# A change to a kernel

A Trainium2 kernel in Tile for eight cores. Each change is traced through the code before it is run; then its result is given, and at the end why.

## The inputs

From the reference program:

~~~python
D_MODEL = 1024
BATCH = 1
SEQ = 256
DEPTH = 2
CHUNK = 64
D_MIX = D_MODEL
D_MLSTM = D_MIX // 2
N_MLSTM_HEADS = 4
DH_MLSTM = D_MLSTM // N_MLSTM_HEADS
D_LRU = D_MIX - D_MLSTM
N_LRU_BLOCKS = 8
DB_LRU = D_LRU // N_LRU_BLOCKS
CONV_WIDTH = 4
LRU_C = 8.0
D_FF = 2816
N_EXPERTS = 8
TOP_K = 2
N_DENSE = (DEPTH + 1) // 2
N_MOE = DEPTH // 2
EPS = 1e-6
SPLITS = (D_MLSTM, 2 * D_MLSTM, 3 * D_MLSTM, 4 * D_MLSTM,
          4 * D_MLSTM + N_MLSTM_HEADS, 4 * D_MLSTM + 2 * N_MLSTM_HEADS,
          4 * D_MLSTM + 2 * N_MLSTM_HEADS + D_LRU)
D_IN = 4 * D_MLSTM + 2 * N_MLSTM_HEADS + 2 * D_LRU
kernel_name = 'hybrid_mlstm_rglru_moe_trunk'
~~~

The reference program's inputs, by name, type and shape, before any split over the cores:

~~~text
x: bfloat16 [1, 256, 1024]
c: bfloat16 [1, 1024]
w_ada: bfloat16 [2, 1024, 6144]
b_ada: bfloat16 [2, 6144]
g_norm_mix: bfloat16 [2, 1024]
g_norm_ffn: bfloat16 [2, 1024]
w_in: bfloat16 [2, 1024, 3080]
w_conv_qk: bfloat16 [2, 4, 1024]
b_conv_qk: bfloat16 [2, 1024]
b_gates: bfloat16 [2, 8]
w_conv_lru: bfloat16 [2, 4, 512]
b_conv_lru: bfloat16 [2, 512]
w_lru_a: bfloat16 [2, 8, 64, 64]
b_lru_a: bfloat16 [2, 512]
w_lru_x: bfloat16 [2, 8, 64, 64]
b_lru_x: bfloat16 [2, 512]
lru_lambda: bfloat16 [2, 512]
g_mix_out: bfloat16 [2, 1024]
w_out: bfloat16 [2, 1024, 1024]
w_ff_gate: bfloat16 [1, 1024, 2816]
w_ff_up: bfloat16 [1, 1024, 2816]
w_ff_down: bfloat16 [1, 2816, 1024]
w_router: bfloat16 [1, 1024, 8]
b_router: bfloat16 [1, 8]
w_exp_gate: bfloat16 [1, 8, 1024, 2816]
w_exp_up: bfloat16 [1, 8, 1024, 2816]
w_exp_down: bfloat16 [1, 8, 2816, 1024]
g_final: bfloat16 [1024]
~~~

## The kernel

This version passes the check below. Parts that the changes do not touch are left out, as marked.

~~~python
import math
import concourse.bass as bass
from concourse import mybir
BF = mybir.dt.bfloat16
F32 = mybir.dt.float32
AF = mybir.ActivationFunctionType
OP = mybir.AluOpType
AX = mybir.AxisListType
GROUPS = [list(range(8))]
ALL = ("core_a", "core_b", "hbm")
D = 1024
T = 256
FF = 2816
FFS = 352
EPS = 1e-6
NEG = -1e30
CAP = 96
SET6 = "natural_log_exp_and_others"
SET18 = "silu_and_others"
SETE = "exp_and_others"
SETQ = "sqrt_and_others"
FT = [(0, 128), (128, 128), (256, 96)]
# ... lines 23 to 44 left out
def kernel(tc, ins, outs):
    nc = tc.nc
    out = outs[0][0]
    V, S, P, G, SP = nc.vector, nc.scalar, nc.tensor, nc.gpsimd, nc.sync
# ... lines 49 to 59 left out
    with ExitStack() as es:
        cst = es.enter_context(tc.sbuf_pool(name="cst", bufs=1))
        wk = es.enter_context(tc.sbuf_pool(name="wk", bufs=1))
        big = es.enter_context(tc.sbuf_pool(name="big", bufs=33))
        pp = es.enter_context(tc.psum_pool(name="pp", bufs=8))
        def ps(shape, dt=F32):
            return pp.tile(shape, dt, name="ps", tag="ps")
        ET = mybir.EngineType
        es.enter_context(tc.manual_schedule(engines={ET.PE, ET.Activation, ET.DVE, ET.SP, ET.Pool}))
        def w2(shape, dt, name, bufs=None):
            tag = {"tg": "ri", "tu": "g2", "me": "sge", "fm": "u", "fb": "gl", "ig": "row", "fg": "row", "th": "sge", "fa": "row", "Bc": "row", "cr": "row", "Mr": "row", "mt": "row", "yo": "qx", "hsel": "Wt", "act0": "qk0", "act1": "qk1", "act2": "zp0"}.get(name, name)
            return wk.tile(shape, dt, name=name, tag=tag, bufs=bufs or (4 if tag == "row" else 2 if tag in ("qx", "ri", "sge", "g2", "mact", "selt") else 1))
        ident_src = cst.tile([128, 128], BF, name="onesb")
        onesb = ident_src
        prowA = cst.tile([16, 128], BF, name="prowA")
        prowA2 = cst.tile([10, 128], BF, name="prowA2")
        V.memset(prowA[:], 0.0)
        prow = cst.tile([40, 128], BF, name="prow")
        V.memset(prow[:], 0.0)
        def ld(dst, src, eng=None):
            return (eng or SP).dma_start(out=dst, in_=src)
        def after(d, gate):
            tc.add_manual_dep(d.ins, gate.ins.name, mybir.DependencyInfo(mybir.DependencyClass.Sync, mybir.DependencyReason.DATA), reason="gate")
            return d
        xmsg0 = cst.tile([128, 286], BF, name="xmsg0")
        xin = cst.tile([128, 2, 128], BF, name="xin")
        prowC = cst.tile([8, 128], BF, name="prowC")
# ... lines 87 to 91 left out
        adaA = big.tile([128, 2, 8, 128], BF, name="adaA", tag="s4k")
# ... lines 93 to 98 left out
        def load_ada(lst, l, n, base, i0, i1):
            for i in range(i0, i1):
                t = big.tile([128, 8, 256], BF, name=f"ada{l}_{i}", tag="s4k")
                ld(t[:], ins["w_ada"][l][:, bass.ds(sp_pid * n + (base + 256 * i), 256)].rearrange("(k p) f -> p k f", p=128))
                lst.append(t)
        wins, wouts = [], []
        def alloc_layer_in(l):
            wa = big.tile([128, 8, 256], BF, name=f"wina{l}", tag="s4k")
            wb = big.tile([128, 8, 194], BF, name=f"winb{l}", tag="s4k")
            wk_ = cst.tile([128, 8, 128], BF, name=f"wink{l}")
            wins.append((wa, wb, wk_))
        def load_layer_in(l, part, gate=None):
            src = ins["w_in"][l].rearrange("(k p) f -> p k f", p=128)
            wa, wb, wk_ = wins[l]
            if part == 0:
                g = [ld(wb[:, :, 0:128], src[:, :, bass.ds(sp_h * 128 + 1024, 128)]),
                     ld(wb[:, :, 128:192], src[:, :, bass.ds(sp_pid * 64 + 1536, 64)])]
            else:
                g = [ld(wa[:, :, 0:64], src[:, :, bass.ds(sp_pid * 64 + 2056, 64)]),
                     ld(wa[:, :, 64:128], src[:, :, bass.ds(sp_pid * 64 + 2568, 64)]),
                     ld(wa[:, :, 128:256], src[:, :, bass.ds(sp_h * 128, 128)]),
                     ld(wk_[:], src[:, :, bass.ds(sp_h * 128 + 512, 128)])]
            if gate is not None:
                after(g[0], gate)
        def load_layer_out(l):
            wo = cst.tile([128, 8, 128], BF, name=f"wout{l}")
            ld(wo[0:64], ins["w_out"][l, 0:512, :].rearrange("(r i) f -> i r f", i=64))
            ld(wo[64:128], ins["w_out"][l, 512:1024, :].rearrange("(r i) f -> i r f", i=64))
            wouts.append(wo)
        bgr = cst.tile([1, 16], BF, name="bgr")
# ... lines 129 to 132 left out
        onesf = cst.tile([128, 128], F32, name="onesf")
        V.memset(onesf[:], 1.0)
        identf = cst.tile([128, 128], F32, name="identf")
        G.affine_select(out=identf[:], in_=onesf[:], pattern=[[-1, 128]], compare_op=OP.is_equal, fill=0.0, base=0, channel_multiplier=1)
        identb = cst.tile([128, 128], BF, name="identb")
        G.affine_select(out=identb[:], in_=onesb[:], pattern=[[-1, 128]], compare_op=OP.is_equal, fill=0.0, base=0, channel_multiplier=1)
        cq = ins["w_conv_qk"].rearrange("l j f -> (l j) f")
        wlru = cst.tile([64, 2, 128], BF, name="wlru")
        ghm = cst.tile([1, 2, 64], BF, name="ghm")
        brr = cst.tile([1, 8], BF, name="brr")
        gfr = cst.tile([1, 128], BF, name="gfr")
# ... lines 144 to 154 left out
        def load_gu(dst, nm, gate=None):
            for k0, k1 in ((0, 5), (5, 8)):
                t = big.tile([128, k1 - k0, FFS], BF, name=f"{nm}{k0}", tag="s4k")
                d = ld(t[:], ins[nm][0].rearrange("(k p) f -> p k f", p=128)[:, k0:k1])
                if gate is not None and k0 == 0:
                    after(d, gate)
                dst += [t[:, k - k0, :] for k in range(k0, k1)]
        def load_ffn_rest(gate):
            load_gu(wfu, "w_ff_up", gate)
            for i0, i1 in ((0, 2), (2, 3)):
                t = big.tile([128, i1 - i0, D], BF, name=f"wfd{i0}", tag="s4k")
                for i in range(i0, i1):
                    o, n = FT[i]
                    ld(t[0:n, i - i0, :], ins["w_ff_down"][0, o:o + n, :])
                    wfd.append(t[:, i - i0, :])
        weg, weu, wed = [], [], []
        nexp = [0]
        def load_exp(n, gate=None):
            first = gate is not None
            for _ in range(n):
# ... lines 175 to 179 left out
                if w < 2:
                    wt, nm = ((weg, "w_exp_gate"), (weu, "w_exp_up"))[w]
                    t = big.tile([128, 8, 256], BF, name=f"{nm}{j}", tag="s4k")
                    wt.append(t)
                    d = ld(t[:], ins[nm][0, 0, :, 256 * j:256 * j + 256].rearrange("(k p) f -> p k f", p=128))
                else:
                    t = big.tile([128, 2, D], BF, name=f"wed{j}", tag="s4k")
# ... lines 187 to 191 left out
        upb = cst.tile([128, 128], BF, name="upb")
        G.affine_select(out=upb[:], in_=onesb[:], pattern=[[1, 128]], compare_op=OP.is_gt, fill=0.0, base=0, channel_multiplier=-1)
        maskp = cst.tile([128, 128], BF, name="maskp")
        V.memset(maskp[:], 0.0)
        G.affine_select(out=maskp[:], in_=maskp[:], pattern=[[1, 128]], compare_op=OP.is_ge, fill=-NEG, base=0, channel_multiplier=-1)
        zer = cst.tile([128, 1], F32, name="zer")
        V.memset(zer[:], 0.0)
        upf = cst.tile([128, 128], F32, name="upf")
        G.affine_select(out=upf[:], in_=onesf[:], pattern=[[1, 128]], compare_op=OP.is_ge, fill=0.0, base=0, channel_multiplier=-1)
        iota = cst.tile([128, CAP], BF, name="iota")
        G.iota(iota[:], pattern=[[1, CAP]], base=0, channel_multiplier=0, allow_small_or_imprecise_dtypes=True)
        qtr = cst.tile([128, 1], F32, name="qtr")
        V.memset(qtr[:], 0.25)
        epst = cst.tile([128, 1], F32, name="epst")
        V.memset(epst[:], EPS)
        bgc = cst.tile([1, 2, 194], BF, name="bgc")
        V.memset(bgc[:], 0.0)
        dyn = cst.tile([128, 1], F32, name="dyn")
# ... lines 210 to 212 left out
        condb = cst.tile([128, 8], BF, name="condb")
        S.activation(condb[:], pt[:, 0:8], AF.Silu)
        S.preload_act_table_set(SET6)
        parA = cst.tile([128, 16], F32, name="parA")
        def warm(n):
            pd = ps([128, T])
            for _ in range(n):
                P.matmul(pd[:, 0:T], lhsT=onesb[:], rhs=identf[:].bitcast(BF), start=True, stop=True)
        def allgather(dst, src, pat="R p f -> S p R f"):
            dst, src = (ap if ap.dtype == F32 else ap.bitcast(F32) for ap in (dst, src))
            with tc.collective(replica_groups=GROUPS, shared_outs=[dst], sems=1) as cc:
                n = cc.remote_dma_broadcast_einops(dst, src, remote_sem=cc.sems[0], repeat=pat)
                cc.wait_inc(cc.sems[0], n, acquire=[dst])
        def alltoall(dst, src, pat="R p S f -> S p R f"):
            with tc.collective(replica_groups=GROUPS, shared_outs=[dst], sems=1) as cc:
                n = cc.remote_dma_broadcast_einops(dst, src, remote_sem=cc.sems[0], rearrange=pat)
                cc.wait_inc(cc.sems[0], n, acquire=[dst])
        warm(8)
        own = cst.tile([128, 12], F32, name="own")
        def gemv(cols, pm):
            for i, w in enumerate(cols):
                for k in range(8):
                    P.matmul(pm[:, i:i + 1], lhsT=w[:, k, :], rhs=condb[:, k:k + 1], start=(k == 0), stop=(k == 7))
        mod0 = cst.tile([128, 48], F32, name="mod0")
        mod1 = cst.tile([128, 48], F32, name="mod1")
        def pick(l, c0, c1):
            m = (mod0, mod1)[l]
            V.tensor_copy(own[:, 6 * l + c0:6 * l + c1], m[:, 8 * c0:8 * c1].rearrange("p (c j) -> p c j", j=8)[:, :, bass.ds(v_pid, 1)].rearrange("p c j -> p (c j)"))
        Gs = cst.tile([128, 4], F32, name="Gs")
        def mkG(l, f):
            V.scalar_tensor_tensor(Gs[:, 2 * l + f:2 * l + f + 1], own[:, 6 * l + 3 * f + 1:6 * l + 3 * f + 2], 1.0, parA[:, 12 + 2 * f + l:13 + 2 * f + l], op0=OP.add, op1=OP.mult)
        m2 = cst.tile([128, 6], F32, name="m2")
        xT = cst.tile([128, T], F32, name="xT")
# ... lines 246 to 248 left out
        V.tensor_copy(xT[:], px[:].rearrange("p a t -> p (a t)"))
        sq0 = w2([128, T], BF, "sq")
        S.activation(sq0[:], xT[:], AF.Square)
        pt = ps([128, 32], BF)
        P.transpose(pt[:, 0:16], prowA[0:16, :], identb[0:16, 0:16])
# ... lines 254 to 259 left out
        def send_x(gi):
            w = (286, 274, 262)[gi]
            msg = xmsg0 if gi == 0 else w2([128, w], BF, "xmsg")
            if gi:
                sq = w2([128, T], BF, "sq")
                S.activation(sq[:], xT[:], AF.Square)
            else:
                sq = sq0
            V.tensor_scalar(msg[:, 0:256], xT[:], Gs[:, gi:gi + 1], None, op0=OP.mult)
            pq = ps([128, 2])
            for a in range(2):
                P.matmul(pq[:, a:a + 1], lhsT=sq[:, 128 * a:128 * a + 128], rhs=onesb[:, 0:1], start=True, stop=True)
            c = (0, 3, 6)[gi]
            V.tensor_copy(msg[:, 256:258], own[:, c:c + 1].to_broadcast([128, 2]))
# ... lines 274 to 276 left out
            ev = wk.tile([128, 8, w], BF, name="xev", tag="ev", bufs=2)
# ... lines 278 to 283 left out
        par = cst.tile([128, 40], F32, name="par")
        V.tensor_copy(par[:], pt[:, 0:40])
        sp_t = cst.tile([64, 2], F32, name="sp_t")
        S.activation(sp_t[:], par[0:64, 34:36], AF.Abs)
        S.activation(sp_t[:], sp_t[:], AF.Exp, scale=-1.0)
        S.activation(sp_t[:], sp_t[:], AF.Ln, bias=1.0)
        mxl = cst.tile([64, 2], F32, name="mxl")
        V.tensor_scalar(mxl[:], par[0:64, 34:36], -1.0, 0.0, op0=OP.mult, op1=OP.max)
        cs8 = cst.tile([64, 2], F32, name="cs8")
        V.tensor_tensor(cs8[:], mxl[:], sp_t[:], op=OP.add)
        V.tensor_scalar(cs8[:], cs8[:], -4.0, None, op0=OP.mult)
        nbl = cst.tile([128, 2], F32, name="nbl")
        V.tensor_scalar(nbl[:], par[:, 30:32], 0.5, None, op0=OP.mult)
        hgl = cst.tile([128, 2], F32, name="hgl")
        V.tensor_scalar(hgl[64:128, :], par[64:128, 36:38], 0.5, None, op0=OP.mult)
        wsum = cst.tile([128, 6], F32, name="wsum")
        V.tensor_reduce(wsum[:, 0:4], par[:, 0:16].rearrange("p (g j) -> p g j", j=4), axis=AX.X, op=OP.add)
        V.tensor_reduce(wsum[0:64, 4:6], par[0:64, 20:28].rearrange("p (g j) -> p g j", j=4), axis=AX.X, op=OP.add)
        def diags(l, E):
            dg = cst.tile([128, 2, 4, 128], BF, name="dg")
            dgl = cst.tile([64, 4, 64], BF, name="dgl")
            for j in range(4):
                c = 20 + 4 * l + j
                E.tensor_scalar(dgl[:, j, :], identb[0:64, 0:64], par[0:64, c:c + 1], None, op0=OP.mult)
            for gi in range(2):
                for j in range(4):
                    c = 8 * gi + 4 * l + j
                    E.tensor_scalar(dg[:, gi, j, :], identb[:], par[:, c:c + 1], None, op0=OP.mult)
            return dg, dgl
        ghb = cst.tile([128, 2, 64], F32, name="ghb")
        gfb = cst.tile([128, 128], F32, name="gfb")
        def late_rows():
            pg = ps([128, 128])
            P.matmul(pg[:, 0:128], lhsT=onesb[0:1, :], rhs=ghm[:].rearrange("p l f -> p (l f)"), start=True, stop=True)
            V.tensor_scalar(ghb[:].rearrange("p l f -> p (l f)"), pg[:, 0:128], 0.5, None, op0=OP.mult)
        def late_rows2():
            pg = ps([128, 128])
            P.matmul(pg[:, 0:128], lhsT=onesb[0:1, :], rhs=gfr[:], start=True, stop=True)
            V.tensor_copy(gfb[:], pg[:, 0:128])
        def pick_gates(ev, l):
            wb = wins[l][1]
            V.tensor_copy(wb[:, :, 192:193], ev[:, :, bass.ds(v_h + (262 + 8 * l), 1)])
            V.tensor_copy(wb[:, :, 193:194], ev[:, :, bass.ds(v_h + (266 + 8 * l), 1)])
        def rstd_ln(parts, n, name):
            ss = w2([128, 2], F32, name + "ss")
            g = V.tensor_reduce(ss[:], parts.rearrange("p r a -> p a r"), axis=AX.X, op=OP.add)
            lnv = w2([128, 2], F32, name + "ln")
            S.activation(lnv[:], ss[:], AF.Ln, scale=1.0 / n, bias=epst[:])
            return lnv, g
        def rstd_exp(lnv, name):
            rs = w2([128, 2], F32, name + "rs")
            S.activation(rs[:], lnv[:], AF.Exp, scale=-0.5)
            return rs
        def bcast_rows(col):
            pb = ps([128, T])
            for a in range(2):
                P.matmul(pb[:, 128 * a:128 * a + 128], lhsT=col[:, a:a + 1].to_broadcast([128, 128]), rhs=identf[:], start=True, stop=True)
            return pb
        def vo_shift(l, lhs):
            pr = ps([128, 194])
            for k in range(8):
                P.matmul(pr[:, 0:194], lhsT=lhs(k).to_broadcast([128, 128]), rhs=wins[l][1][:, k, :], start=(k == 0), stop=False)
            P.matmul(pr[:, 0:194], lhsT=onesb[0:1, :], rhs=bgc[:, l, :], start=False, stop=True)
            shv = w2([128, 194], F32, "shv")
            S.activation(shv[:], pr[:, 0:194], AF.Copy)
            return shv
        def mixer(l, ev, dgs, first=False, shv=None):
# ... lines 351 to 358 left out
            NT = T + 1
            pvo = []
            def z_vo(a):
                p = ps([128, 194])
                for k in range(8):
                    P.matmul(p[:, 0:194], lhsT=ev[:, k, 128 * a:128 * a + 128], rhs=wb[:, k, :], start=(k == 0), stop=(k == 7))
                pvo.append(p)
            z_vo(0)
            pb = bcast_rows(lnv)
            rb = w2([128, T], F32, "rb")
            S.activation(rb[:], pb[:, 0:T], AF.Exp, scale=-0.5)
            rs = rstd_exp(lnv, "nrm")
            z_vo(1)
# ... lines 372 to 377 left out
            S.activation(fa[:], gif[:, 1, :], AF.Abs)
            S.activation(fa[:], fa[:], AF.Exp, scale=-1.0)
            S.activation(fa[:], fa[:], AF.Ln, bias=1.0)
            S.preload_act_table_set(SETE)
# ... lines 382 to 392 left out
            V.tensor_scalar(zl[:, 0:3], sc[0:64, 2:3].to_broadcast([64, 3]), -1.0, None, op0=OP.mult)
            gl = w2([128, T], F32, "gl")
            V.tensor_tensor(gl[64:128, :], px[64:128, 0:T], rb[64:128, :], op=OP.mult)
            V.scalar_tensor_tensor(cb[0:64, 2:3], sc[0:64, 2:3], wsum[0:64, 4 + l:5 + l], par[0:64, 28 + l:29 + l], op0=OP.mult, op1=OP.add)
            pz, zps, pcvs, ths, qk = [], [], [], [], []
            def z_qk(gi):
                pq = ps([128, NT])
                for k in range(8):
                    P.matmul(pq[:, 0:NT], lhsT=(wk_[:, k, :] if gi else wa[:, k, 128:256]), rhs=ev[:, k, 0:NT], start=(k == 0), stop=(k == 7))
                pz.append(pq)
            def zp_qk(gi):
                V.tensor_copy(sc[:, gi:gi + 1], pz[gi][:, T:NT])
                zp = w2([128, 3 + T], BF, f"zp{gi}")
                V.tensor_tensor(zp[:, 3:3 + T], pz[gi][:, 0:T], rb[:], op=OP.mult)
                V.tensor_scalar(zp[:, 0:3], sc[:, gi:gi + 1].to_broadcast([128, 3]), -1.0, None, op0=OP.mult)
                V.scalar_tensor_tensor(cb[:, gi:gi + 1], sc[:, gi:gi + 1], wsum[:, 2 * gi + l:2 * gi + l + 1], par[:, 16 + 2 * gi + l:17 + 2 * gi + l], op0=OP.mult, op1=OP.add)
                V.tensor_scalar(cbh[:, gi:gi + 1], cb[:, gi:gi + 1], 0.5, None, op0=OP.mult)
                zps.append(zp)
            def conv_qk(gi):
                pcv = ps([128, T])
                for j in range(4):
                    P.matmul(pcv[:, 0:T], lhsT=dg[:, gi, j, :], rhs=zps[gi][:, j:j + T], start=(j == 0), stop=(j == 3))
                th = w2([128, T], F32, "th")
                S.activation(th[:], pcv[:, 0:T], AF.Tanh, scale=0.5, bias=cbh[:, gi:gi + 1])
                pcvs.append(pcv)
                ths.append(th)
            def silu_qk():
                qxs = []
                for gi in range(2):
                    qx = w2([128, T], F32, "qx")
                    V.tensor_scalar(qx[:], pcvs[gi][:, 0:T], cb[:, gi:gi + 1], None, op0=OP.add)
                    qxs.append(qx)
                for gi in range(2):
                    qt = w2([128, T], BF, f"qk{gi}")
                    V.scalar_tensor_tensor(qt[:], ths[gi][:], 1.0, qxs[gi][:], op0=OP.add, op1=OP.mult)
                    qk.append(qt)
# ... lines 429 to 433 left out
            S.activation(xcb[:], pcl[:, 0:T], AF.Identity, bias=cb[0:64, 2:3])
            glb = w2([128, T], F32, "glb")
            G.tensor_scalar(glb[64:128, :], gl[64:128, :], sc[64:128, 2:3], None, op0=OP.add)
            kk = math.sqrt(2.0 / math.pi)
            g2 = w2([128, T], F32, "g2")
            S.activation(g2[64:128, :], gl[64:128, :], AF.Square, bias=sc[64:128, 2:3])
            G.tensor_scalar(g2[64:128, :], g2[64:128, :], 0.044715 * kk, kk, op0=OP.mult, op1=OP.add)
            G.tensor_tensor(g2[64:128, :], g2[64:128, :], glb[64:128, :], op=OP.mult)
            so = w2([128, 2, 64], F32, "so")
            zp_qk(0)
# ... lines 444 to 457 left out
            for a in range(2):
                V.scalar_tensor_tensor(v1[:, a, 0:128], pvo[a][:, 0:128], rs[:, a:a + 1], shv[:, 0:128], op0=OP.mult, op1=OP.add)
            S.activation(so[:], so[:], AF.Tanh, scale=0.5)
            zp_qk(1)
            pri = ps([128, T])
            P.matmul(pri[:, 0:T], lhsT=wlru[:, l, :], rhs=xcb[:], start=True, stop=True)
            ri = w2([128, T], F32, "ri")
            S.activation(ri[:], pri[:, 0:T], AF.Tanh, scale=0.5, bias=nbl[:, l:l + 1])
            pC = bcast_rows(cc)
            Mr = w2([128, 384], F32, "Mrep")
# ... lines 468 to 472 left out
            aa = w2([64, T], F32, "aa")
            S.activation(aa[:], ri[0:64, :], AF.Exp, scale=cs8[:, l:l + 1], bias=cs8[:, l:l + 1])
            a2 = w2([64, T], F32, "a2")
            G.tensor_scalar(a2[:], aa[:], 0.9999999, None, op0=OP.min)
            G.tensor_tensor(a2[:], a2[:], aa[:], op=OP.mult)
            S.activation(g2[64:128, :], g2[64:128, :], AF.Tanh)
            G.tensor_scalar(g2[64:128, :], g2[64:128, :], 1.0, None, op0=OP.add)
            G.tensor_tensor(g2[64:128, :], g2[64:128, :], glb[64:128, :], op=OP.mult)
            silu_qk()
            pcol = ps([128, 2])
# ... lines 483 to 490 left out
            Wt = w2([128, 384], F32, "Wt")
            S.activation(Wt[:, 0:256], Mr[:, 0:256], AF.Exp, scale=-1.0, bias=cc_[:, 0:1])
            S.activation(Wt[:, 256:384], Mr[:, 256:384], AF.Exp, scale=-1.0, bias=cc_[:, 1:2])
            S.preload_act_table_set(SET6)
            S.activation(emn[:], emn[:], AF.Exp, scale=-1.0)
            Pt = w2([128, 384], BF, "Pt")
            V.tensor_tensor(Pt[:], pS[:, 0:384], Wt[:], op=OP.mult)
            u = w2([64, T], F32, "u")
            V.scalar_tensor_tensor(u[:], ri[64:128, :], 1.0, xc[:], op0=OP.add, op1=OP.mult)
            if first:
                late_rows()
            S.activation(a2[:], a2[:], AF.Ln, scale=-0.25, bias=qtr[0:64, :])
            S.activation(a2[:], a2[:], AF.Exp, scale=0.5)
            pv = ps([128, 2, 129])
            P.matmul(pv[:, 0, :], lhsT=Pt[:, 0:128], rhs=v1[:, 0, :], start=True, stop=True)
# ... lines 506 to 517 left out
            ssm = w2([128, 2], F32, "ssm")
            junk = w2([128, 128], F32, "junk")
            for a in range(2):
                S.activation(junk[:], pv[:, a, 0:128], AF.Square, accum_out=ssm[:, a:a + 1])
            V.tensor_tensor(u[:], u[:], a2[:], op=OP.mult)
            hs = w2([64, T], F32, "hs")
            V.tensor_tensor_scan(hs[:], aa[:], u[:], 0.0, op0=OP.mult, op1=OP.add)
            V.scalar_tensor_tensor(ssm[:], dn[:], 1e-36, ssm[:], op0=OP.max, op1=OP.add)
            S.activation(ssm[:], ssm[:], AF.Ln, scale=1.0 / 128)
            S.activation(ssm[:], ssm[:], AF.Exp, scale=-0.5)
            V.scalar_tensor_tensor(g2[64:128, :], g2[64:128, :], 0.5, hs[:], op0=OP.mult, op1=OP.mult)
            sl = w2([128, T], BF, "sl")
            S.activation(sl[64:128, :], g2[64:128, :], AF.Square)
            msg = w2([128, 268], BF, "mmsg")
            hm = w2([128, 2, 64], BF, "hm")
# ... lines 533 to 540 left out
            V.tensor_scalar(msg[64:128, 0:256], g2[64:128, :], par[64:128, 36 + l:37 + l], None, op0=OP.mult)
            S.activation(msg[0:64, 0:256], pt_[:].rearrange("p a t -> p (a t)"), AF.Copy)
            if first:
                V.tensor_tensor(msg[:, 260:268].bitcast(F32), pm2[0][:, 0:4], parA2[:, 0:4], op=OP.add)
# ... lines 545 to 548 left out
        def finish_mixer(l, msg, mid):
            w = 268 if l == 0 else 260
            ev = wk.tile([128, 8, w], BF, name="mev", tag="ev", bufs=2)
# ... lines 552 to 566 left out
            warm(8)
            fb = w2([128, T], F32, "fb")
            S.activation(fb[:], pb[:, 0:T], AF.Copy, scale=own[:, 6 * l + 2:6 * l + 3])
            V.scalar_tensor_tensor(xT[:], pm[:, 0:T], own[:, 6 * l + 2:6 * l + 3], xT[:], op0=OP.mult, op1=OP.add)
            t = w2([128, T], F32, "fm")
            V.tensor_tensor(t[:], pl[:, 0:T], fb[:], op=OP.mult)
            V.tensor_tensor(xT[:], xT[:], t[:], op=OP.add)
            return gate
# ... lines 575 to 590 left out
        parA2 = cst.tile([128, 10], F32, name="parA2")
        def rest_gemv(part):
            if part == 0:
                pt = ps([128, 10], BF)
                P.transpose(pt[:, 0:10], prowA2[:, :], identb[0:10, 0:10])
                V.tensor_copy(parA2[:], pt[:, 0:10])
            pm = ps([128, 6])
            gemv([t[:, :, 128 * i:128 * i + 128] for t in (adaC if part else adaB) for i in range(2)], pm)
            return pm
        msg, sent = mixer(0, ev, dgs, first=True)
        load_ffn_rest(sent)
        def mid0():
            alloc_layer_in(1)
            pick_gates(ev, 1)
            late_rows2()
            warm(11)
# ... lines 607 to 617 left out
        bff = cst.tile([128, 6], F32, name="bff")
        NT = T + 1
        for i, (o, n) in enumerate(FT):
            pgu = []
            for gi, wt in enumerate((wfg, wfu)):
# ... lines 623 to 626 left out
                if i == 0 and gi == 0:
                    pb = bcast_rows(lnv)
                    S.activation(rb[:], pb[:, 0:T], AF.Exp, scale=-0.5)
                    S.preload_act_table_set(SET18)
            tg = w2([128, T], F32, "tg")
# ... lines 632 to 641 left out
        fmsg = cst.tile([128, 8, T], BF, name="fmsg", tag="am")
        pds = {}
        def down(c, i):
            o, n = FT[i]
            if i == 0:
                pds[c] = ps([128, T])
            P.matmul(pds[c][:, 0:T], lhsT=wfd[i][0:n, 128 * c:128 * c + 128], rhs=act[i][0:n, :], start=(i == 0), stop=(i == 2))
# ... lines 649 to 651 left out
        for c in range(8):
            for i in range(2 if c < 6 else 0, 3):
                down(c, i)
            if c % 2:
                sent = S.activation(fmsg[:, c, :], pds[c][:, 0:T], AF.Copy)
            else:
                V.tensor_copy(fmsg[:, c, :], pds[c][:, 0:T])
        fev = cst.tile([128, 8, T], BF, name="fev", tag="ae")
# ... lines 660 to 666 left out
        shb = cst.tile([128, 8], BF, name="shb")
# ... lines 668 to 677 left out
        wrf = cst.tile([128, 8], F32, name="wrf")
        V.tensor_copy(wrf[:], xmsg0[:, 278:286])
        msg, sent = mixer(1, ev, dgs, shv=shv1)
        load_exp(3, sent)
        pqr = []
        def mid1():
            pq = ps([128, 26])
            P.matmul(pq[:, 18:26], lhsT=own[:, 9:10].to_broadcast([128, 128]), rhs=wrf[:], start=True, stop=True)
            pqr.append(pq)
            warm(10)
        finish_mixer(1, msg, mid1)
        em = cst.tile([128, 308], BF, name="em")
        xg = wk.tile([128, T], F32, name="xg", tag="gl")
        sq = w2([128, T], BF, "sq")
        S.activation(sq[:], xT[:], AF.Square)
        V.tensor_scalar(xg[:], xT[:], Gs[:, 3:4], None, op0=OP.mult)
        ptk = ps([128, 2, 128])
        for a in range(2):
            P.transpose(ptk[:, a, :], xg[:, 128 * a:128 * a + 128], identf[:])
        pq = pqr[0]
        for a in range(2):
            P.matmul(pq[:, a:a + 1], lhsT=sq[:, 128 * a:128 * a + 128], rhs=onesb[:, 0:1], start=True, stop=True)
            P.matmul(pq[:, 2 + 8 * a:10 + 8 * a], lhsT=xg[:, 128 * a:128 * a + 128], rhs=wrf[:], start=True, stop=True)
        S.activation(em[:, 0:256], ptk[:].rearrange("p a t -> p (a t)"), AF.Copy)
        S.preload_act_table_set(SETQ)
        sent = V.tensor_copy(em[:, 256:308].bitcast(F32), pq[:, 0:26])
        eev = wk.tile([128, 8, 308], BF, name="eev", tag="ev", bufs=2)
        allgather(eev[:], em[:])
        load_exp(33, sent)
        xtok = wk.tile([128, 2, 128], F32, name="xtok", tag="xc")
        ptk = ps([128, 2, 128])
        for a in range(2):
            P.transpose(ptk[:, a, :], xT[:, 128 * a:128 * a + 128], identf[:])
        V.tensor_copy(xtok[:], ptk[:])
        pl = ps([128, 136])
        P.matmul(pl[:, 0:8], lhsT=onesb[0:1, :], rhs=brr[:], start=True, stop=True)
        P.matmul(pl[:, 8:136], lhsT=mod1[:, 47:48].to_broadcast([128, 128]), rhs=identf[:], start=True, stop=True)
        gt7 = cst.tile([128, 128], F32, name="gt7")
        brb = cst.tile([128, 8], F32, name="brb")
        V.tensor_copy(brb[:], pl[:, 0:8])
        V.tensor_copy(gt7[:], pl[:, 8:136])
        warm(29)
        lgb = cst.tile([128, 8], F32, name="lgb")
        st = eev[:, :, 256:308].bitcast(F32)
        red = cst.tile([128, 26], F32, name="red")
        stt = st.rearrange("p r c -> p c r")
        V.tensor_reduce(red[:, 0:2], stt[:, 0:2, :], axis=AX.X, op=OP.add)
        rms = cst.tile([128, 2], F32, name="rms")
        S.activation(rms[:], red[:, 0:2], AF.Sqrt, scale=1.0 / D, bias=epst[:])
        S.preload_act_table_set(SET18)
        V.tensor_reduce(red[:, 2:26], stt[:, 2:26, :], axis=AX.X, op=OP.add)
        V.tensor_tensor(lgb[:], red[:, 18:26], brb[:], op=OP.add)
        lg = cst.tile([128, 2, 8], F32, name="lg")
        mx = cst.tile([128, 2, 8], F32, name="mx")
        rs2 = cst.tile([128, 2], F32, name="rs2")
        for a in range(2):
            V.scalar_tensor_tensor(lg[:, a, :], lgb[:], rms[:, a:a + 1], red[:, 2 + 8 * a:10 + 8 * a], op0=OP.mult, op1=OP.add)
        for a in range(2):
            V.max(mx[:, a, :], lg[:, a, :])
        own_l = lg[:, :, bass.ds(v_pid, 1)].rearrange("p a o -> p (a o)")
        maskb2 = cst.tile([128, 2], BF, name="maskb2")
        V.tensor_tensor(maskb2[:], own_l, mx[:, :, 1], op=OP.is_ge)
        V.reciprocal(rs2[:], rms[:])
        mask = cst.tile([128, 2], F32, name="mask")
        V.tensor_tensor(mask[:], own_l, mx[:, :, 1], op=OP.is_ge)
        mrs = cst.tile([128, 2], F32, name="mrs")
        V.tensor_tensor(mrs[:], mask[:], rs2[:], op=OP.mult)
        ppos = ps([128, 3])
        P.matmul(ppos[:, 0:1], lhsT=upb[:], rhs=maskb2[:, 0:1], start=True, stop=True)
        P.matmul(ppos[:, 1:2], lhsT=upb[:], rhs=maskb2[:, 1:2], start=True, stop=False)
        P.matmul(ppos[:, 1:2], lhsT=onesb[:], rhs=maskb2[:, 0:1], start=False, stop=True)
        P.matmul(ppos[0:1, 2:3], lhsT=maskb2[:, 0:1], rhs=onesb[:, 0:1], start=True, stop=False)
        P.matmul(ppos[0:1, 2:3], lhsT=maskb2[:, 1:2], rhs=onesb[:, 0:1], start=False, stop=True)
        warm(4)
        pos = cst.tile([128, 2], F32, name="pos")
        cnt = cst.tile([1, 1], mybir.dt.int32, name="cnt")
        gate = cst.tile([128, 2], F32, name="gate")
        ymsg = cst.tile([128, 8, 2, 128], BF, name="ymsg", tag="am")
        acts = wk.tile([128, 22, CAP], BF, name="acts", tag="ev", bufs=2)
        def moe_pass(base):
            if base:
                posb = w2([128, 2], F32, "posb")
                V.tensor_scalar(posb[:], pos[:], -float(base), None, op0=OP.add)
            else:
                posb = ppos
            sel = w2([128, 2, CAP], BF, "sel")
            selg = w2([128, 2, CAP], BF, "selg")
            for a in range(2):
                V.tensor_scalar(sel[:, a, :], iota[:], posb[:, a:a + 1], mrs[:, a:a + 1], op0=OP.is_equal, op1=OP.mult)
            if not base:
                gd = cst.tile([128, 2], F32, name="gd")
                V.scalar_tensor_tensor(gd[:], own_l, 2.0, mx[:, :, 0], op0=OP.mult, op1=OP.subtract)
                V.tensor_tensor(gd[:], gd[:], mx[:, :, 1], op=OP.subtract)
                V.tensor_tensor(gd[:], gd[:], rs2[:], op=OP.mult)
            hsel = w2([128, 8, CAP], BF, "hsel")
            for c0, c1 in ((0, 4), (4, 6), (6, 8)):
                pge = ps([128, c1 - c0, CAP])
                for j in range(c0, c1):
                    for a in range(2):
                        P.matmul(pge[:, j - c0, :], lhsT=eev[:, j, 128 * a:128 * a + 128], rhs=sel[:, a, :], start=(a == 0), stop=(a == 1))
                if c0 == 4:
                    for j in range(2):
                        S.activation(hsel[:, 4 + j, :], pge[:, j, :], AF.Identity, bias=mod1[:, 28 + j:29 + j])
                else:
                    for k in range(c0, c1, 2):
                        V.tensor_tensor(hsel[:, k:k + 2, :], pge[:, k - c0:k - c0 + 2, :], mod1[:, 24 + k:26 + k, None].to_broadcast([128, 2, CAP]), op=OP.add)
            if not base:
                S.activation(gd[:], gd[:], AF.Tanh, scale=0.5)
                V.tensor_copy(cnt[:], ppos[0:1, 2:3])
                V.tensor_copy(pos[:], ppos[:, 0:2])
                posb = pos
                V.tensor_scalar(gate[:], gd[:], 1.0, 0.5, op0=OP.add, op1=OP.mult)
                V.tensor_tensor(gate[:], gate[:], mask[:], op=OP.mult)
            for a in range(2):
                V.tensor_scalar(selg[:, a, :], iota[:], posb[:, a:a + 1], gate[:, a:a + 1], op0=OP.is_equal, op1=OP.mult)
            selT = w2([CAP, 2, 128], BF, "selT")
            yT = [ps([128, CAP]) for _ in range(4)]
            def down4(j):
                for m in range(2):
                    for c in range(4):
                        P.matmul(yT[c][:, 0:CAP], lhsT=wed[j][:, m, 128 * c:128 * c + 128], rhs=acts[:, 2 * j + m, :], start=(j == 0 and m == 0), stop=(j == 10 and m == 1))
            for j in range(11):
                pg = ps([128, 2, 2, CAP])
                for gi, wt in enumerate((weg, weu)):
                    for m in range(2):
                        for k in range(8):
                            P.matmul(pg[:, gi, m, :], lhsT=wt[j][:, k, 128 * m:128 * m + 128], rhs=hsel[:, k, :], start=(k == 0), stop=(k == 7))
                e = w2([128, 2, CAP], F32, "me")
                S.activation(e[:], pg[:, 0], AF.Silu)
                V.tensor_tensor(acts[:, 2 * j:2 * j + 2, :], pg[:, 1], e[:], op=OP.mult)
                if j:
                    down4(j - 1)
                if j == 2:
                    psT = ps([CAP, 2, 128], BF)
                    for a in range(2):
                        P.transpose(psT[:, a, :], selg[:, a, :], identb[:])
                    V.tensor_copy(selT[:], psT[:])
            ysT = w2([128, 8, CAP], BF, "ysT", bufs=1)
            ysS = w2([CAP, 8, 128], BF, "ys", bufs=1)
            def cp(c, dst, src, sc=None):
                if c % 2:
                    S.activation(dst, src, AF.Copy, **({} if sc is None else {"scale": sc}))
                elif sc is None:
                    V.tensor_copy(dst, src)
                else:
                    V.tensor_scalar(dst, src, sc, None, op0=OP.mult)
            def gtf(c):
                return mod1[:, 40 + c:41 + c]
            def last(c, inner={}):
                p = ps([128, CAP])
                for i in range(22):
                    if i in inner:
                        inner[i]()
                    if c == 4 and i == 20:
                        down4(10)
                        for q in range(4):
                            cp(q, ysT[:, q, :], yT[q][:, 0:CAP], gtf(q))
                    P.matmul(p[:, 0:CAP], lhsT=wed[i // 2][:, i % 2, 128 * c:128 * c + 128], rhs=acts[:, i, :], start=(i == 0), stop=(i == 21))
                yT.append(p)
                cp(c, ysT[:, c, :], p[:, 0:CAP], gtf(c))
            def turn(c0, c1):
                p = ps([CAP, c1 - c0, 128], BF)
                for c in range(c0, c1):
                    P.transpose(p[:, c - c0, :], ysT[:, c, :], identb[:])
                cp(c1 // 2, ysS[:, c0:c1, :], p[:])
            def scatter(c, on=None):
                p = ps([128, 2, 128])
                for a in range(2):
                    P.matmul(p[:, a, :], lhsT=selT[:, a, :], rhs=ysS[:, c, :], start=True, stop=True)
                if base:
                    V.tensor_tensor(ymsg[:, c], p[:], ymsg[:, c], op=OP.add)
                else:
                    cp(c if on is None else on, ymsg[:, c], p[:])
            last(4)
            last(5, {9: lambda: turn(0, 2), 13: lambda: turn(2, 4)})
            scatter(0)
            scatter(1)
            last(6, {0: lambda: scatter(2), 4: lambda: scatter(3), 8: lambda: turn(4, 6), 21: lambda: scatter(4)})
            p = ps([CAP, 128])
            for i in range(22):
                P.matmul(p[:, 0:128], lhsT=acts[:, i, :], rhs=wed[i // 2][:, i % 2, 896:1024], start=(i == 0), stop=(i == 21))
                if i == 1:
                    scatter(5)
                if i == 9:
                    turn(6, 7)
                if i == 16:
                    scatter(6, 1)
            V.tensor_tensor(ysS[:, 7, :], p[:, 0:128], gt7[0:CAP, :], op=OP.mult)
            for a in range(2):
                p = ps([128, 128])
                P.matmul(p[:], lhsT=selT[:, a, :], rhs=ysS[:, 7, :], start=True, stop=True)
                if base:
                    V.tensor_tensor(ymsg[:, 7, a, :], p[:], ymsg[:, 7, a, :], op=OP.add)
                else:
                    cp(a, ymsg[:, 7, a, :], p[:])
        moe_pass(0)
        cv = nc.values_load(cnt[0:1, 0:1], min_val=0, max_val=256)
        with tc.If(cv > CAP, preferred_fallthrough_block=True):
            moe_pass(CAP)
            moe_pass(2 * CAP)
        yev = cst.tile([128, 8, 256], BF, name="yev", tag="ae")
        alltoall(yev[:], ymsg[:].rearrange("p s a f -> p s (a f)"))
        S.preload_act_table_set(SETQ)
        ysum = wk.tile([128, 2, 128], F32, name="ysum", tag="gl")
        xf = wk.tile([128, 2, 128], F32, name="xf", tag="u")
        xp = wk.tile([128, 128], F32, name="xp", tag="glb")
        om = cst.tile([128, 260], BF, name="om")
        ssf = om[:, 256:260].bitcast(F32)
        for r in range(4, 8):
            G.tensor_tensor(xp[:], yev[:, r, 128:256], xtok[:, 1, :] if r == 4 else xp[:], op=OP.add)
        V.tensor_reduce(ysum[:, 0, :], yev[:, :, 0:128].rearrange("p r f -> p f r"), axis=AX.X, op=OP.add)
        V.tensor_tensor(xf[:, 0, :], ysum[:, 0, :], xtok[:, 0, :], op=OP.add)
        V.tensor_reduce(ysum[:, 1, :], yev[:, 0:4, 128:256].rearrange("p r f -> p f r"), axis=AX.X, op=OP.add)
        G.tensor_tensor(om[:, 0:128], xf[:, 0, :], gfb[:], op=OP.mult)
        V.tensor_tensor(xf[:, 1, :], ysum[:, 1, :], xp[:], op=OP.add)
        V.tensor_tensor(om[:, 128:256], xf[:, 1, :], gfb[:], op=OP.mult)
        for a in range(2):
            junk = w2([128, 128], F32, ("junk", "fb")[a])
            S.activation(junk[:], xf[:, a, :], AF.Square, accum_out=ssf[:, a:a + 1])
        oev = wk.tile([128, 8, 260], BF, name="oev", tag="ev", bufs=2)
        allgather(oev[:], om[:])
        ssr = w2([128, 2], F32, "oss")
        V.tensor_reduce(ssr[:], oev[:, :, 256:260].bitcast(F32).rearrange("p r a -> p a r"), axis=AX.X, op=OP.add)
        rsf = w2([128, 2], F32, "ors")
        S.activation(rsf[:], ssr[:], AF.Sqrt, scale=1.0 / D, bias=epst[:])
        V.reciprocal(rsf[:], rsf[:])
        osb = cst.tile([128, 2, D], BF, name="osb", tag="am")
        for a in range(2):
            for q in range(2):
                src = oev[:, 4 * q:4 * q + 4, 128 * a:128 * a + 128]
                dst = osb[:, a, 512 * q:512 * q + 512].rearrange("p (r f) -> p r f", r=4)
                if a == q == 0:
                    S.activation(dst[:, 2:4], src[:, 2:4], AF.Copy, scale=rsf[:, 0:1])
                    V.tensor_scalar(dst[:, 0:2], src[:, 0:2], rsf[:, 0:1], None, op0=OP.mult)
                else:
                    V.tensor_scalar(dst, src, rsf[:, a:a + 1], None, op0=OP.mult)
                SP.dma_start(out=out[128 * a:128 * a + 128, 512 * q:512 * q + 512], in_=osb[:, a, 512 * q:512 * q + 512])
~~~

## The check

Each version is built for the chip and then run in the instruction-level simulator with its race detector on. The run must end, and the outputs must be finite and agree with the reference within bounds. A version can fail by a data race, a semaphore race, a deadlock, NaN or inf, wrong values, a read of memory that it has not written, or a refusal by the build. The simulator fills memory that was never written with NaN and refuses most reads of bytes that still belong to an earlier tile. Tile gives a tile its slot at its first write; tiles of one tag take their slots in the order in which the code first writes them, while other ready work may be reordered; a deadlock over slots is found when the kernel is built. The race detector takes semaphore waits and drains, with what follows from them, as order. Queue order serves between TensorE's matmuls and transposes, except in the row-tile case below; on another engine it does not order a compute instruction's write after an earlier compute instruction's read, whatever the distance. It also counts as data races, when nothing orders them, two engines on one PSUM bank and 32-partition quadrant, reads included; two matmuls from different row tiles of one tiling mode into one bank and quadrant; and two Pool instructions in which different Q7 cores both read or both write the same 16 partitions, the cores being counted from each operand's start partition. A wait on an engine's compute instruction covers its earlier compute instructions. Most reads of SBUF or PSUM bytes last written under another tensor's name are refused, padding included.

## Change 1, to the kernel above

~~~diff
--- before.py
+++ after.py
@@ -878,22 +878,22 @@
         yev = cst.tile([128, 8, 256], BF, name="yev", tag="ae")
         alltoall(yev[:], ymsg[:].rearrange("p s a f -> p s (a f)"))
         S.preload_act_table_set(SETQ)
-        ysum = wk.tile([128, 2, 128], F32, name="ysum", tag="gl")
-        xf = wk.tile([128, 2, 128], F32, name="xf", tag="u")
-        xp = wk.tile([128, 128], F32, name="xp", tag="glb")
+        ysum = [wk.tile([128, 128], F32, name=f"ysum{a}", tag=("gl", "sq")[a]) for a in range(2)]
+        xf = [wk.tile([128, 128], F32, name=f"xf{a}", tag=("u", "glb")[a]) for a in range(2)]
+        xp = wk.tile([128, 128], F32, name="xp", tag="qk1")
         om = cst.tile([128, 260], BF, name="om")
         ssf = om[:, 256:260].bitcast(F32)
         for r in range(4, 8):
             G.tensor_tensor(xp[:], yev[:, r, 128:256], xtok[:, 1, :] if r == 4 else xp[:], op=OP.add)
-        V.tensor_reduce(ysum[:, 0, :], yev[:, :, 0:128].rearrange("p r f -> p f r"), axis=AX.X, op=OP.add)
-        V.tensor_tensor(xf[:, 0, :], ysum[:, 0, :], xtok[:, 0, :], op=OP.add)
-        V.tensor_reduce(ysum[:, 1, :], yev[:, 0:4, 128:256].rearrange("p r f -> p f r"), axis=AX.X, op=OP.add)
-        G.tensor_tensor(om[:, 0:128], xf[:, 0, :], gfb[:], op=OP.mult)
-        V.tensor_tensor(xf[:, 1, :], ysum[:, 1, :], xp[:], op=OP.add)
-        V.tensor_tensor(om[:, 128:256], xf[:, 1, :], gfb[:], op=OP.mult)
+        V.tensor_reduce(ysum[0][:], yev[:, :, 0:128].rearrange("p r f -> p f r"), axis=AX.X, op=OP.add)
+        V.tensor_reduce(ysum[1][:], yev[:, 0:4, 128:256].rearrange("p r f -> p f r"), axis=AX.X, op=OP.add)
+        V.tensor_tensor(xf[0][:], ysum[0][:], xtok[:, 0, :], op=OP.add)
+        V.tensor_tensor(xf[1][:], ysum[1][:], xp[:], op=OP.add)
+        V.tensor_tensor(om[:, 0:128], xf[0][:], gfb[:], op=OP.mult)
+        V.tensor_tensor(om[:, 128:256], xf[1][:], gfb[:], op=OP.mult)
         for a in range(2):
-            junk = w2([128, 128], F32, ("junk", "fb")[a])
-            S.activation(junk[:], xf[:, a, :], AF.Square, accum_out=ssf[:, a:a + 1])
+            junk = w2([128, 128], F32, "junk")
+            S.activation(junk[:], xf[a][:], AF.Square, accum_out=ssf[:, a:a + 1])
         oev = wk.tile([128, 8, 260], BF, name="oev", tag="ev", bufs=2)
         allgather(oev[:], om[:])
         ssr = w2([128, 2], F32, "oss")
@@ -907,8 +907,8 @@
                 src = oev[:, 4 * q:4 * q + 4, 128 * a:128 * a + 128]
                 dst = osb[:, a, 512 * q:512 * q + 512].rearrange("p (r f) -> p r f", r=4)
                 if a == q == 0:
-                    S.activation(dst[:, 2:4], src[:, 2:4], AF.Copy, scale=rsf[:, 0:1])
-                    V.tensor_scalar(dst[:, 0:2], src[:, 0:2], rsf[:, 0:1], None, op0=OP.mult)
+                    S.activation(dst[:, 3:4], src[:, 3:4], AF.Copy, scale=rsf[:, 0:1])
+                    V.tensor_scalar(dst[:, 0:3], src[:, 0:3], rsf[:, 0:1], None, op0=OP.mult)
                 else:
                     V.tensor_scalar(dst, src, rsf[:, a:a + 1], None, op0=OP.mult)
                 SP.dma_start(out=out[128 * a:128 * a + 128, 512 * q:512 * q + 512], in_=osb[:, a, 512 * q:512 * q + 512])
~~~

### Trace

1. The hunks in order.
   - Hunk 1a: `ysum` and `xf` become lists of two [128,128] F32 tiles. Their tags are gl and sq for `ysum`, u and glb for `xf`. `xp` moves from tag glb to tag qk1.
   - Hunk 1b: the VectorE order changes to reduce 0, reduce 1, add 0, add 1, om 0, om 1. The product into `om[:, 0:128]` moves from Pool to VectorE.
   - Hunk 1c: both Square scratch tiles are named `junk`. The second was `fb`, which `w2` maps to tag gl.
   - Hunk 2: for a == q == 0 the ScalarE/VectorE split of the four blocks moves from 2/2 to 1/3.
   - No PSUM tile and no explicit semaphore is touched.

2. Slot sizes and buffer counts come first. A [128,128] F32 tile takes 512 bytes per partition. Tag sq holds `w2([128, T], BF, "sq")`, 256 × 2 = 512 bytes. Tag qk1 holds `qt = w2([128, T], BF, f"qk{gi}")`, also 512 bytes. Tags gl, u and glb have F32 tiles of T columns, 1024 bytes, so 512 fits. `w2` gives bufs 1 to sq, qk1, gl, u and glb, since only row, qx, ri, sge, g2, mact and selt get more. The new `wk.tile` calls name no bufs and the pool has `bufs=1`. Counts agree and no tag grows.

3. Is any new tile placed on a slot whose previous tile is still needed later?
   - sq: the last earlier tile is the `sq` before `ptk`, written by `S.activation(sq[:], xT[:], AF.Square)`. It is read by `P.matmul(pq[:, a:a + 1], lhsT=sq[:, ...]`, before the `em` gather. `ysum[1]` is written after the `yev` exchange, and nothing after it asks for tag sq.
   - qk1: the last printed tenant is mixer(1)'s `qt` for gi = 1, written by `V.scalar_tensor_tensor(qt[:], ...)`. It is a mixer operand, and mixer(1) ends long before. The tag map's `act1` belongs to the dense layer, whose `act[i]` is read in `down`, earlier still. `moe_pass` uses posb, sel, selg, Wt (for hsel), selT, sge (for me), ysT and ys: none is qk1.
   - gl: `fb` of finish_mixer, then `xg`, whose readers are the transposes and the router matmuls, then `ysum[0]`.
   - u: mixer `u`, then `fm`, then `xf[0]`.
   - glb: mixer `glb`, then `xf[1]`.
   Each tag is a straight chain in code order. Tile makes the first write wait for the release of the earlier tile, including readers on other engines. For example, Pool's first write of `xp` waits for the accessors of `qt`, and VectorE's first write of `xf[1]` waits for Pool's work on `glb`. All those accessors precede it, so no slot cycle forms.

4. Are all bytes written under their own names before they are read? `ysum[0][:]` and `ysum[1][:]` are written whole by the two reduces, 128 columns each. `xf[a][:]` is written whole by the two adds. `xp` is written by Pool at r = 4 from `yev` and `xtok[:, 1, :]`. At r = 5, 6, 7 it reads itself in place. Partitions 0 to 127 start at 0 in every operand, so each Q7 core stays on its own 16. No first read precedes its writer.

5. Do the sums still hold? Token half 0 is reduce over r = 0..7 plus `xtok[:, 0, :]`. Half 1 is reduce over r = 0..3 (`yev[:, 0:4, 128:256]`) plus `xp`, which carries r = 4..7 and `xtok[:, 1, :]`. Every block is counted once. The reduce output is F32, so accumulation precision is unchanged. Shapes are [128,128] against [128,128] throughout, with legal SBUF operands starting at partition 0.

6. VectorE order: could it block in a cycle? Add 1 waits for Pool's r = 7 step. Pool needs `yev`, `xtok` and the qk1 slot, none of which depends on add 0, add 1 or om. Om 0 now queues behind that wait, which costs time only. The same-engine read-after-writes, reduce 0 to add 0 and add 0 to om 0, are between tracked tiles, so Tile gives them their order.

7. Does the removed Pool product take an order with it? `om[:, 0:128]`, `om[:, 128:256]` and `ssf` together fill columns 0 to 259. The first two are now written by VectorE and the last by ScalarE's `accum_out`. `allgather(oev[:], om[:])` reads the whole of `om`, so it depends on both engines' writes. Pool's last compute is `xp`, joined through `xf[1]`. `gfb` was written by `V.tensor_copy(gfb[:], pg[:, 0:128])` in `late_rows2`, called in `mid0`, long before. No later tile reuses the slots of `xp`, `xtok` or `yev`, so no write is left unordered behind Pool's reads.

8. The two `junk` tiles now share one slot with bufs 1. Trip a = 0 writes the first and trip a = 1 first-writes the second. The only accessor of the first is the preceding ScalarE activation, so the release is met when it completes. Nobody reads either tile. `ssf[:, 0:1]` and `ssf[:, 1:2]` are distinct words: `om` column 256 is at byte 512, aligned for F32. Dropping the gl request is in fact needed less than before, since gl now ends with `ysum[0]`. This is one more wait on ScalarE, with no cycle.

9. `oev` takes a slot of tag ev with two buffers, after `eev` and `acts`. The diff touches no accessor of either, so its ready condition is unaltered. `yev` (tag ae) and `osb` (tag am) have the same tenants as before.

10. Hunk 2: `dst` is [128, 4, 128]. ScalarE writes index 3 and VectorE indices 0, 1, 2. Together they cover columns 0 to 511 of `osb[:, 0, ...]` without overlap, and `src[:, 3:4]` and `src[:, 0:3]` match them. Each result is scaled by `rsf[:, 0:1]`, an F32 [128,1] column. An outer count of 3 is odd, but only speed could change. The output DMA reads all 512 columns, so it depends on both writers. The other three (a, q) pairs are unchanged.

11. Weighing: the riskiest new access is Pool's first write of `xp` in the qk1 slot, formerly a TensorE operand. It is closed by the lack of any later qk1 request together with the release wait after mixer(1)'s `qt`. Part of mixer and finish_mixer is not printed, so a hidden tenant of sq or qk1 cannot be excluded, but those helpers run before the MoE and would also precede these writes. The sums, coverage and orders hold, and the forecast is that the version passes.

Verdict before the run: it passes the check (chance of passing: 95 in 100).

### Result

The version passed the check.

## Why change 1 passed

A near version deadlocked:

~~~text
concourse.bass_interp.DeadlockException: Deadlock detected!
Tile ysum0_3505 (needed by I-3515, InstTensorReduce from kernel.py::888) is waiting for a slot of tag 'gl' of pool 'wk' (bufs=1); all of that tag's slots are held by fb_3509.
If the tiles on a line above must be live at the same time, raise bufs= for their tag or give some of them another tag.
Core 0, ins I-3516, InstTensorReduce from kernel.py::889 deadlocked waiting for instruction I-3515, InstTensorReduce from kernel.py::888 to start in instruction I-3516
Core 0, ins I-3517, InstTensorTensor from kernel.py::890 deadlocked waiting for instruction I-3515, InstTensorReduce from kernel.py::888 to complete in instruction I-3517
[cut]
~~~

From that version to this one:

~~~diff
--- before.py
+++ after.py
@@ -879,7 +879,7 @@
         alltoall(yev[:], ymsg[:].rearrange("p s a f -> p s (a f)"))
         S.preload_act_table_set(SETQ)
-        ysum = [wk.tile([128, 128], F32, name=f"ysum{a}", tag=("gl", "xl")[a]) for a in range(2)]
+        ysum = [wk.tile([128, 128], F32, name=f"ysum{a}", tag=("gl", "sq")[a]) for a in range(2)]
         xf = [wk.tile([128, 128], F32, name=f"xf{a}", tag=("u", "glb")[a]) for a in range(2)]
-        xp = w2([128, 128], F32, "fb")
+        xp = wk.tile([128, 128], F32, name="xp", tag="qk1")
         om = cst.tile([128, 260], BF, name="om")
         ssf = om[:, 256:260].bitcast(F32)
~~~

The place that could most easily break is `xp`. Pool writes it first, through r = 4..7, and its last reader is `V.tensor_tensor(xf[1][:], ysum[1][:], xp[:], op=OP.add)`. That add stands behind the reduce into `ysum[0]` on VectorE, whose order is kept by the manual schedule. So `xp` and `ysum[0]` must be live together.

`xp = wk.tile([128, 128], F32, name="xp", tag="qk1")` permits this. The five new tiles use gl, sq, u, glb and qk1, one slot each and no tag twice.

The near version had `w2([128, 128], F32, "fb")`, and the map in `w2` turns "fb" into "gl", the tag of `ysum[0]`. With bufs=1, fb_3509 held the slot. I-3515, the reduce that writes ysum0_3505, waited for it, and I-3516 and I-3517 waited for I-3515. The release of fb needs the second add, further down the same queue, a line the message as cut does not show. Hence the cycle.

The other differing tag, "xl" against "sq", is not named in the message. The deciding rule is the slot rule, a slot taken at first write and kept until the accessors are done, plus the map in the code. The near version gave no program, so nothing reached a chip.

The trace in hindsight. The forecast was right. Step 3 decided it: in its chains gl goes from `xg` to `ysum[0]` and `xp` follows `qt` on qk1, so reduce 0 does not wait for the release of `xp`. Step 6 rightly shows that Pool waits for no add, but that alone does not exclude the near version's cycle, where fb already held gl and it was reduce 0 that waited. The remark in step 8 on dropping the gl request is unclear: the kernel above passed with that request. The recounts hold: 512 bytes for each new tile, `om` column 256 at byte 512, columns 0 to 259, blocks 0 to 2 against 3. In step 11 "formerly a TensorE operand" rests on left-out mixer lines, as does the absence of a hidden tenant of qk1 after `qt`; the pass settles that doubt for the build and the simulator. Step 3 could have set the five new tags against each other outright.

To carry over. When scratch tiles are moved to other tags, resolve each name through the alias map. Then check, for tiles of one single-buffer tag, that the earlier tile's last reader does not stand behind the later tile's first write on the same in-order queue.
